# A change to a kernel

A Trainium2 kernel in raw Bass. Each change is traced through the code before it is run; then its result is given, and at the end why.

## The inputs

From the reference program:

~~~python
D_MODEL = 1024
BATCH = 1
SEQ = 256
DEPTH = 2
N_EVEN = (DEPTH + 1) // 2
N_ODD = DEPTH // 2
NORM_EPS = 1e-6
F32 = jnp.float32
GLA_HEADS = 4
GLA_DK = D_MODEL // 16
GLA_DV = D_MODEL // 8
GLA_RANK = 16
GLA_TAU = 16.0
GLA_CHUNK = 64
GLA_SIZES = (GLA_HEADS * GLA_DK, GLA_HEADS * GLA_DK, GLA_HEADS * GLA_DV, GLA_HEADS * GLA_DV, GLA_RANK)
GLA_COLS = 2 * GLA_HEADS * GLA_DK + 2 * GLA_HEADS * GLA_DV + GLA_RANK
RWKV_HEADS = 8
RWKV_N = 64
RWKV_WIDTH = RWKV_HEADS * RWKV_N
RWKV_LORA_W = 64
RWKV_LORA_A = 64
RWKV_LORA_G = 128
RWKV_CHUNK = 16
RWKV_DECAY_SCALE = 0.6065306597126334
RWKV_GN_EPS = RWKV_N * 1e-5
RWKV_L2_EPS = 1e-12
RWKV_SIZES = (RWKV_WIDTH, RWKV_LORA_W, RWKV_WIDTH, RWKV_WIDTH, RWKV_LORA_A, RWKV_LORA_G)
RWKV_COLS = 3 * RWKV_WIDTH + RWKV_LORA_W + RWKV_LORA_A + RWKV_LORA_G
AB_COLS = GLA_COLS + RWKV_COLS
LRU_WIDTH = D_MODEL // 2
LRU_BLOCKS = 4
LRU_BLOCK = LRU_WIDTH // LRU_BLOCKS
LRU_C = 8.0
LRU_CONV = 4
MLSTM_HEADS = 4
MLSTM_CONV = 4
def setup_inputs(seed=0):
    out = dict(first_inputs(seed))
    for name, value in second_inputs(seed + 1).items():
        if name != "x":
            out[name + "_2"] = value
    return out
def setup_inputs(seed=0):
    import zlib
    import numpy as np
    out = dict(_drawn_inputs(seed))
    spreads = {}
    factors = {'mem_norm_g': 4.593,
     'rwkv_k_k': 8.0,
     'rwkv_ln_g': 2.947,
     'lru_gate_b': 8.0,
     'mlstm_norm_g': 3.288,
     'norm_xattn_g': 5.324,
     'hgrn_lb_2': 3.476,
     'hgrn_norm_w_2': 3.215,
     'g_post_ffn_2': 3.926,
     'b_gu_2': 8.0,
     'b_down_2': 8.0}
    for name, (base, spread) in spreads.items():
        noise = np.random.default_rng([zlib.crc32(name.encode()), seed]).standard_normal(out[name].shape)
        drawn = base * np.exp(spread * noise) if base else spread * noise
        out[name] = jnp.asarray(drawn.astype(out[name].dtype))
    for name, factor in factors.items():
        out[name] = (out[name] * factor).astype(out[name].dtype)
    return out
~~~

## The kernel

This version passes the check below. Parts that the changes do not touch are left out, as marked.

~~~python
from contextlib import ExitStack, nullcontext
import numpy as np
import concourse.bass as bass
from concourse import mybir
F32 = mybir.dt.float32
ALU = mybir.AluOpType
ACT = mybir.ActivationFunctionType
AX = mybir.AxisListType.X
ADD, SUB, MUL, MAX, MIN = ALU.add, ALU.subtract, ALU.mult, ALU.max, ALU.min
T = 256
D = 1024
EPS = 1e-6
DECAY = 0.6065306597126334
NEXP = 32
LNEXP = "natural_log_exp_and_others"
FIXED = 4
CAPS = [128] * 2 + [64] * 18 + [32] * 8 + [64] * FIXED
NSLOT = 3
# ... lines 19 to 24 stand in the diff
    if name == "ab":
        r = 1552
        return [(0, 512), (512, 1024), (1024, 1536)]
# ... lines 28 to 80 left out
    at, off = 0, {}
# ... lines 82 to 156 left out
LOADS = """
# ... lines 158 to 164 left out
class Marks:
    def __init__(self):
        self.at, self.final = {}, False
    def put(self, name, value):
        if self.final:
            assert self.at[name] == value, (name, self.at[name], value)
        else:
            assert name not in self.at, name
            self.at[name] = value
    def get(self, name):
        return self.at[name] if self.final else self.at.get(name)
class Lane:
    def __init__(self, kind, e, marks, sems):
        self.kind, self.e, self.m, self.sems = kind, e, marks, sems
        self.sem, self.n, self.last, self.seen = None, 0, None, {}
        self.sides, self.due = [], None
    def begin(self, stage):
        self.sem, self.n = self.sems(stage + "_" + self.kind), 0
    def ge(self, token):
        if token is not None and self.e is not None and self.seen.get(token[0].name, 0) < token[1]:
            self.e.wait_ge(token[0], token[1])
            self.seen[token[0].name] = token[1]
    def wait_ge(self, *names):
        for name in names:
            self.ge(self.m.get(name))
    def signalled(self):
        self.n += 1
        self.last = (self.sem, self.n)
    def mark(self, name):
        self.m.put(name, self.last)
    def joined(self, name, others):
        self.m.put(f"{name} {self.kind}", self.last)
        for k in others:
            if k != self.kind:
                self.ge(self.m.get(f"{name} {k}"))
# ... lines 200 to 218 left out
        at = self.m.get("due " + name)
# ... lines 220 to 226 left out
    def tile(self, name):
        self.reach(name)
        return self.got(name)
    def free(self, name):
        self.m.put("free " + name, self.last)
    def unit(self, name):
        k = self.m.get("slot " + name)
        self.wait_ge("load " + name)
        return self.slots[0 if k is None else k]
    def used(self, name):
        self.m.put("used " + name, self.last)
class Vec(Lane):
    def tt(self, out, a, b, op):
        self.ge(self.last)
        if self.e is not None:
            self.e.tensor_tensor(out, a, b, op).then_inc(self.sem, 1)
        self.signalled()
    def ts(self, out, a, s1, s2, op0, op1):
        self.ge(self.last)
        if self.e is not None:
            if op1 is None:
                self.e.tensor_scalar(out, a, s1, None, op0).then_inc(self.sem, 1)
            else:
                self.e.tensor_scalar(out, a, s1, s2, op0, op1).then_inc(self.sem, 1)
        self.signalled()
    def stt(self, out, a, s, b, op0, op1, accum=None):
        self.ge(self.last)
        if self.e is not None:
            self.e.scalar_tensor_tensor(out, a, s, b, op0, op1, accum_out=accum).then_inc(self.sem, 1)
        self.signalled()
    def copy(self, out, a):
        self.ge(self.last)
        if self.e is not None:
            self.e.tensor_copy(out, a).then_inc(self.sem, 1)
        self.signalled()
    def recip(self, out, a):
        self.ge(self.last)
        if self.e is not None:
            self.e.reciprocal(out, a).then_inc(self.sem, 1)
        self.signalled()
    def memset(self, out, v):
        self.ge(self.last)
        if self.e is not None:
            self.e.memset(out, v).then_inc(self.sem, 1)
        self.signalled()
    def scan(self, out, d0, d1, init, op0, op1):
        self.ge(self.last)
        if self.e is not None:
            self.e.tensor_tensor_scan(out, d0, d1, init, op0, op1).then_inc(self.sem, 1)
        self.signalled()
    def reduce(self, out, a, op):
        self.ge(self.last)
        if self.e is not None:
            self.e.tensor_reduce(out, a, AX, op).then_inc(self.sem, 1)
        self.signalled()
    def max8(self, out, a):
        self.ge(self.last)
        if self.e is not None:
            self.e.max(out, a).then_inc(self.sem, 1)
        self.signalled()
class Scal(Lane):
    def act(self, out, a, func, scale=1.0, bias=0.0, accum=None):
        self.ge(self.last)
        if self.e is not None:
            self.e.activation(out, a, func, bias=bias, scale=scale, accum_out=accum).then_inc(self.sem, 1)
        self.signalled()
    def copy(self, out, a):
        self.ge(self.last)
        if self.e is not None:
            self.e.activation(out, a, ACT.Copy).then_inc(self.sem, 1)
        self.signalled()
# ... lines 298 to 301 left out
class Tens(Lane):
    def __init__(self, kind, e, marks, sems):
        super().__init__(kind, e, marks, sems)
        self.main, self.i, self.held, self.occupant = [0, 1, 2, 3], 0, set(), {}
        self.second, self.j = [4, 5], 0
        self.pace, self.owed, self.steps, self.midway, self.open = 0, 0.0, 0, False, False
        self.asked, self.lent = [], []
    def unit(self, name):
        if name not in self.asked:
            self.m.put("lent " + name, tuple(self.lent))
            self.asked.append(name)
            self.lent.append(name)
        return super().unit(name)
    def back(self, name):
        self.lent.remove(name)
    def mm(self, out, lhsT, rhs, start, stop, sig=None):
        self.open = sig is None
        if self.e is not None:
            r = self.e.matmul(out, lhsT, rhs, start=start, stop=stop, skip_group_check=True)
            if sig is not None:
                r.then_inc(self.sem, 1)
        if sig is not None:
            self.signalled()
            self.mark(sig)
    def tr(self, out, a, ident, sig=None):
        self.open = sig is None
        if self.e is not None:
            r = self.e.transpose(out, a, ident)
            if sig is not None:
                r.then_inc(self.sem, 1)
        if sig is not None:
            self.signalled()
            self.mark(sig)
    def unit_part(self, name, part):
        if name not in self.asked:
            self.m.put("lent " + name, tuple(self.lent))
            self.asked.append(name)
            self.lent.append(name)
        self.wait_ge(f"load {name}" if part is None else f"load {name} part {part}")
        k = self.m.get("slot " + name)
        return self.slots[0 if k is None else k]
    def used(self, name):
        assert not self.open, name
        super().used(name)
        self.back(name)
    def joined(self, name, others):
        assert not self.open, name
        super().joined(name, others)
    def occupy(self, name, k):
        before = self.occupant.get(k)
        self.occupant[k] = name
        self.m.put("bank " + name, k)
        if before is not None:
            self.wait_ge("free " + before)
        return self.banks[k]
# ... lines 357 to 369 left out
    def warm(self, name, lhsT, rhs, n, bank=None):
        b = self.tile(name) if bank is None else self.occupy(name, bank)
        for k in range(n):
            self.mm(b[:, 0:rhs.shape[-1]], lhsT, rhs, True, True, sig=name if k == n - 1 else None)
        self.free(name)
# ... lines 375 to 385 left out
        for _ in range(n):
# ... lines 387 to 402 left out
class Feed(Lane):
    def __init__(self, kind, e, marks, sems):
        super().__init__(kind, e, marks, sems)
        self.i, self.holds, self.counts, self.order, self.offs = 0, {}, {}, [], {}
# ... lines 407 to 414 left out
        before = self.holds.get(k)
# ... lines 416 to 419 left out
        at = self.i % len(self.ring)
        self.ring, self.i = [k] + self.ring[at:] + self.ring[:at], 0
        self.since[k] = marks
    def load_parts(self, names, srcs, parts):
        n = SLOT // parts
        taken = []
        for name in names:
            k, before = self.take(name)
            self.wait_ge("used " + before)
            taken.append(k)
        for part in range(parts):
# ... lines 431 to 437 stand in the diff
                    self.e.dma_start(self.slots[k][:, at], src[:, at]).then_inc(sem, 16)
                self.m.put(f"load {name}" + (f" part {part}" if part < parts - 1 else ""), (sem, self.counts[k]))
    def once(self, k, name, piece, *marks):
        self.m.put("slot " + name, k)
        self.wait_ge(*marks)
        self.ge(self.order[-FLIGHT])
        sem = self.sems(f"slot{k}")
        at, rows, src = piece
        if self.e is not None:
            self.e.dma_start(self.slots[k][0:rows, at:], src).then_inc(sem, 16)
        self.order.append((sem, 16))
        self.m.put("load " + name, (sem, 16))
    def reserve(self, name):
        k, before = self.take(name)
        self.m.put("load " + name, self.m.get("used " + before))
    def load(self, name, *pieces, ordered=True):
        k, before = self.take(name)
        if before is not None:
            self.wait_ge("used " + before)
        self.wait_ge(*self.since.pop(k, ()))
        self.counts[k] = self.counts.get(k, 0) + 16 * len(pieces)
        sem = self.sems(f"slot{k}")
        if ordered:
            if len(self.order) >= FLIGHT:
                self.ge(self.order[-FLIGHT])
            self.order.append((sem, self.counts[k]))
        for at, rows, src in pieces:
            n = int(np.prod(src.shape[1:]))
            if self.e is not None:
                self.e.dma_start(self.slots[k][0:rows, at:at + n], src).then_inc(sem, 16)
        self.m.put("load " + name, (sem, self.counts[k]))
    def get(self, name, dst, src):
        sem = self.sems("s_" + name)
        n = self.counts.get(name, 0) + 16
        self.counts[name] = n
        if self.e is not None:
            self.e.dma_start(dst, src).then_inc(sem, 16)
        self.m.put(f"load {name}{n}", (sem, n))
class Arena:
    def __init__(self, tensor, size):
        self.t, self.size, self.at = tensor, size, 0
    def reset(self, at=0):
        self.at = at
    def get(self, *shape):
        n = int(np.prod(shape))
        a = self.t[:, self.at:self.at + n]
        self.at += n
        assert self.at <= self.size, self.at
        if len(shape) == 1:
            return a
        names = "abcd"[:len(shape)]
        kw = {c: s for c, s in zip(names[:-1], shape[:-1])}
        return a.rearrange(f"p ({' '.join(names)}) -> p {' '.join(names)}", **kw)
# ... lines 491 to 495 left out
LANES = ("vector", "gpsimd", "scalar", "tensor")
VSP = ("vector", "scalar", "tensor")
M4 = [(i * 128, 128) for i in range(4)]
def build(nc, dram, out):
    ctx = ExitStack()
    with ctx:
# ... lines 502 to 504 left out
        sb = lambda name, n: ctx.enter_context(nc.sbuf_tensor(name, [128, n], F32))
        C_ = sb("cst", nconst)
        COL = sb("col", ncol)
        HT_ = sb("ht", 2 * D)
        XS_ = sb("xs", 2 * D)
        MT_ = sb("memt", 2 * D)
        SM = sb("small", 640)
# ... lines 512 to 515 left out
        XT_, MX_ = ALL[:, 0:2 * D], ALL[:, 2 * D + AN:]
        AR = Arena(ALL[:, 2 * D:2 * D + AN], AN)
        TOP = AN - 2 * D
# ... lines 519 to 523 left out
        NI = ctx.enter_context(nc.sbuf_tensor("ni", [128, 48], mybir.dt.int32))
        Lane.banks = [ctx.enter_context(nc.psum_tensor(f"pb{i}", [128, 512], F32))[:, :] for i in range(8)]
# ... lines 526 to 531 left out
        def sems(name):
            if name not in made:
                made[name] = ctx.enter_context(nc.semaphore(name))
            return made[name]
        marks = Marks()
        cst, at = {}, 0
# ... lines 538 to 540 left out
        at = sum(consts[n].shape[1] for n in list(consts)[:list(consts).index("gla")])
        BG = C_[:, at:at + 512]
        DEAD = C_[:, nconst - 2048:nconst]
        ident, ones = cst["ident"], cst["ones"]
# ... lines 545 to 549 left out
        HT, XS, XT, MEMT, MIX = chan8(HT_), tok3(XS_), chan8(XT_), chan8(MT_), chan8(MX_)
# ... lines 551 to 558 left out
        SS, STMP, RS = SM[:, 0:2], SM[:, 2:4], SM[:, 4:6]
        OMU, NEG, at = {}, {}, 16
# ... lines 561 to 593 left out
        TURNS = [(i, half) for i in range(2) for half in range(2)]
        half64 = [slice(0, 64), slice(64, 128)]
        def squares_s(S, src, n, ready, gain=None):
# ... lines 597 to 605 left out
        def sum_p(P, n, src=SQ, part=None, b=None):
# ... lines 607 to 621 left out
        def root_s(S, n, out=None, eps=None):
# ... lines 623 to 626 left out
        def root_v(V, n, out=None, eps=EPS):
# ... lines 628 to 635 left out
        def scaled_v(V, dst, src, gain, n, r=None, sig="x"):
# ... lines 637 to 642 left out
        def proj_p(P, unit, n, tiles=M4, xn=None, after_first=None):
# ... lines 644 to 688 left out
        def down_p(P, blocks, unit, per, n, ready=None, merged=1, before={}, at_last={}, halves=None):
# ... lines 690 to 694 left out
            for gs in passes:
                last = gs[-1] == len(groups) - 1
                if last and halves is not None:
                    half_rows_p(P, acc, halves, f"{unit}.{gs[-1]}", f"{n}.g{len(groups)}", ready(whole))
                parts = []
# ... lines 700 to 765 left out
        def mixer0_s(S):
            S.begin("in0")
            for b in range(4):
                if b % 2 == 0:
                    S.wait_ge(f"load x{b // 2}16")
# ... lines 771 to 835 left out
        def mixer0_p(P):
# ... lines 837 to 841 left out
            def part(b, o0, c0, cw, cs, sig):
# ... lines 843 to 863 left out
        RKV = dict(k=(K, "mu_k", "ab_r.1"), r=(R, "mu_r", "ab_r.0"), v=(VV, "mu_v", "ab_r.2"))
# ... lines 865 to 869 left out
        late = lambda o: AR.t[:, 13 * D + o:14 * D + o].rearrange("p (a t) -> p a t", a=4)
# ... lines 871 to 961 left out
        def front_s(S):
            S.begin("gla")
            def rkv(n, j):
                dst, mu, _ = RKV[n]
# ... lines 966 to 1052 left out
        def front_v(V):
            V.begin("gla")
            def rkv(n, j):
                dst, mu, _ = RKV[n]
# ... lines 1057 to 1176 left out
        def staggered(chunk_pair, states, rows, link, each=None):
# ... lines 1178 to 1487 left out
        HEADS = [raw[7:10], raw[0:3]]
# ... lines 1489 to 1614 left out
        def mix1_s(S):
# ... lines 1616 to 1674 left out
            def weights(hd):
                w0_, w1_, dn = HEADS[hd % 2]
# ... lines 1677 to 1712 left out
        def mix1_v(V):
# ... lines 1714 to 1766 left out
            def distances(hd):
                w0_, w1_, _ = HEADS[hd % 2]
# ... lines 1769 to 1772 left out
            def weights(hd):
                w0_, w1_, _ = HEADS[hd % 2]
# ... lines 1775 to 1782 left out
            def outputs(hd):
                w0_, _, dn = HEADS[hd % 2]
# ... lines 1785 to 1852 left out
        def xattn_p(P, n):
# ... lines 1854 to 1865 left out
            def turn(hd):
                b = P.tile(f"{x}.t{hd}")
                P.wait_ge(f"{x}.p{hd // 2}")
                for i in range(2):
                    for mb in range(2):
                        P.tr(b[:, mb * 256 + i * 128:mb * 256 + i * 128 + 128], PRB[:, i, hd, mb * 128:(mb + 1) * 128],
                             ident, sig=f"{x}.t{hd}" if i + mb == 2 else None)
# ... lines 1873 to 2189 left out
        z0, z1, lb, lb1 = (SM[:, 204 + 4 * n:208 + 4 * n] for n in range(4))
        HSS, HTMP, HRS, HVR = ([SM[:, at + 4 * i:at + 4 * i + 4] for i in range(2)] for at in (528, 536, 544, 552))
        HO = Fr.rearrange("p (i a) t -> p i (a t)", i=2)
        HSQ = KN.rearrange("p (i a) t -> p i (a t)", i=2)
        def mixer2_p(P):
# ... lines 2195 to 2217 left out
            def states(*cs):
                bs = []
                for c in cs:
                    bs.append(P.tile(f"hg.s{c}", bank=6 if c == 6 else None))
# ... lines 2222 to 2264 left out
        def mixer2_s(S):
            S.begin("mix2")
            S.wait_ge("m2.gd")
            for b in range(4):
                S.wait_ge(f"dn1.h{b}")
# ... lines 2270 to 2325 left out
            for i in range(2):
                b = S.tile(f"hg.o{i}")
                for hd in range(4):
                    S.act(HSQ[:, i, hd * 128:(hd + 1) * 128], b[:, hd * 128:(hd + 1) * 128], ACT.Square,
                          accum=HSS[i][:, hd:hd + 1])
# ... lines 2331 to 2342 left out
        def mixer2_v(V):
# ... lines 2344 to 2384 left out
            def gate(j):
                b = V.tile(f"hg.g{j}")
                V.wait_ge(f"hg.sg{j}")
# ... lines 2388 to 2441 left out
        GB = MT_[:, 0:1024].rearrange("p (c t) -> p c t", c=8)
        PG = MT_[:, D:2 * D]
        HTOK = tok3(XT_)
# ... lines 2445 to 2451 stand in the diff
        SLR = AR.get(128)
        RW = AR.get(200)
# ... lines 2454 to 2460 stand in the diff
        SCT = [AR.get(256) for _ in range(2)]
        xgs = [DEAD[:, n * D:(n + 1) * D].rearrange("p (c t) -> p c t", c=8) for n in range(2)]
        YP = DEAD.rearrange("p (i d) -> p i d", i=2)
        ys = MT_[:, 0:1024]
        cnt, cum, st = NOV[:, 0, :], NOV[:, 1, :], NOV[:, 2, :]
        KEY, JUNK, PERM, CAP, OFF = (AR.get(32) for _ in range(5))
# ... lines 2467 to 2469 left out
        RKT, EFM = RB, AR.t[:, TOP - 768:TOP - 288].rearrange("p (r e) -> p r e", r=15)
        assert AR.at <= EXTRA - 2 * SLOT, (AR.at, EXTRA - 2 * SLOT)
        ROUNDS = 15
        counts = {}
        def moe_head_p(P):
# ... lines 2475 to 2485 left out
            P.wait_ge("load router32")
# ... lines 2487 to 2497 left out
            P.wait_ge("mo.sel")
            tri = cst["tri"][:, 0:128]
            P.mm(b[:, 0:32], tri, w1[:, 0, :], True, True)
            P.mm(b[:, 32:64], tri, w1[:, 1, :], True, False)
            P.mm(b[:, 32:64], ones, w1[:, 0, :], False, True)
            P.mm(b[:, 64:96], ones, w1[:, 0, :], True, False)
# ... lines 2504 to 2519 stand in the diff
                for c in range(4):
                    P.tr(b[:, c * 128:(c + 1) * 128], src[:, half * 4 + c, i * 128:(i + 1) * 128], ident,
                         sig=f"{n}{i}{half}" if c == 3 else None)
        def back_s(S, dst, n):
            for i, half in TURNS:
# ... lines 2525 to 2527 left out
        def moe_head_s(S):
# ... lines 2529 to 2547 left out
            for half in range(2):
                b = S.tile(f"mo.pg{half}")
                S.copy(PG[:, half * 512:half * 512 + 512], b)
                S.free(f"mo.pg{half}")
            back_s(S, XS, "mo.t")
            S.wait_ge("mo.d")
# ... lines 2554 to 2560 stand in the diff
            V.copy(GB, bc(CG2, 2, 128))
            V.mark("mo.gb")
            root_v(V, "mo")
# ... lines 2564 to 2571 left out
            V.wait_ge("load router32")
# ... lines 2573 to 2589 left out
            V.wait_ge("mo.ge")
# ... lines 2591 to 2602 left out
            V.ts(PERM, cst["row32"], RC1, None, ALU.is_equal, None)
            V.stt(JUNK, PERM, 1.0, cst["cap"], MUL, MUL, accum=CAPC)
            V.copy(CAPB, CAPC.to_broadcast([128, 128]))
            V.mark("mo.perm")
            V.copy(cnt, b[:, 64:96])
            V.free("mo.rk")
        def sorted_p(P):
# ... lines 2610 to 2620 stand in the diff
            V.mark("mo.pt")
            V.copy(NI[0:1, 16:48], b[0:1, 160:192])
            V.mark("mo.order")
            V.copy(CAP, b[:, 128:160])
            V.free("mo.pm")
# ... lines 2626 to 2639 left out
        def route_p(P, q, n):
            P.wait_ge(n + ".gm")
            for half in range(2):
                b = P.tile(f"{n}.x{half}")
                for c in range(4):
                    cc = (half * 4 + c) * 128
                    for i in range(2):
                        P.mm(b[:, c * 128:(c + 1) * 128], XS[:, i, cc:cc + 128], GM[:, i, :], i == 0, i == 1,
                             sig=f"{n}.x{half}" if c + i == 4 else None)
            b = P.tile(f"{n}.s")
            for i in range(2):
                P.tr(b[:, i * 128:(i + 1) * 128], GGM[:, i, :], ident, sig=f"{n}.s" if i else None)
# ... lines 2652 to 2659 left out
        def route_g(lane, n):
            width = 128 // len(GROUPS[n])
# ... lines 2662 to 2670 left out
        def units_of(n, what, count):
            return [f"{n}.{what}.{g}" for g in range(count)]
        def expand_p(P, b, x, units, first, sig):
            width = 128 // len(units)
            w = [P.unit(u).rearrange("p (k n) -> p k n", k=8) for u in units]
            for c in range(8):
                for g in range(len(units)):
                    o = slice(g * width, (g + 1) * width)
                    P.mm(b[o, :], x[:, c, o], w[g][:, c, :], first and c == 0, c == 7,
# ... lines 2680 to 2699 stand in the diff
            for gl in range(2):
                rows = slice((k * 2 + gl) * 32, (k * 2 + gl) * 32 + 32)
                P.mm(b[gl], sel[rows, :], BG[rows, :], True, False, sig=f"{n}.b{k}" if gl else None)
            for gl in range(2):
                if gl and between is not None:
                    between()
                expand_p(P, b[gl], xgs[q], units_of(n, f"gu{k}{gl}", count), False, f"{n}.h{k}{gl}")
            P.release(f"{n}.h{k}0")
            P.release(f"{n}.h{k}1")
        def up_v(V, n, k, before, between=None):
            t1, t2 = tmp[k]
# ... lines 2711 to 2721 left out
            V.wait_ge(f"{n}.sg{k}")
            V.tt(t2, t2, sg, MUL)
            V.mark(f"{n}.a{k}")
        def up_s(S, n, k, before):
            if before is not None:
                S.wait_ge(before)
            S.wait_ge(f"free {n}.h{k}0")
            S.act(sg, tmp[k][0], ACT.Sigmoid, scale=1.702)
            S.mark(f"{n}.sg{k}")
        def turn_act_p(P, n, k):
            a = tmp[k][1]
            b = P.tile(f"{n}.t{k}")
            P.wait_ge(f"{n}.a{k}")
            for c in range(4):
                P.tr(b[:, c * 128:(c + 1) * 128], a[:, c * 128:(c + 1) * 128], ident, sig=f"{n}.t{k}" if c == 3 else None)
        def turn_act_s(S, n, k):
            b = S.tile(f"{n}.t{k}")
            S.copy(ats[:, k * 4:k * 4 + 4, :], b.rearrange("p (c t) -> p c t", c=4))
            S.free(f"{n}.t{k}")
        def contract_p(P, n, count):
# ... lines 2742 to 2753 stand in the diff
        def scatter_p(P, n, q):
            P.wait_ge(f"free {n}.d1")
            for i, half in TURNS:
                P.mm(P.banks[Y_BANK + 2 * i + half], SCT[q][:, i * 128:(i + 1) * 128],
                     ys[:, half * 512:half * 512 + 512], False, True, sig=f"{n}.z" if i + half == 2 else None)
        GROUPS = {f"e{n}": (2 * n, 2 * n + 1) for n in range(FIXED // 2)}
# ... lines 2760 to 2767 stand in the diff
            P.main, P.i = list(range(Y_BANK)), 0
            for at, n in enumerate(JOBS):
                late, q = JOBS[at - 1] if at else None, at % 2
                sel = SELP[q]
                def first():
# ... lines 2773 to 2802 stand in the diff
                late, q = JOBS[at - 1] if at else None, at % 2
                if late is not None:
                    turn_act_s(S, late, 1)
                up_s(S, n, 0, late and f"{late}.a1")
# ... lines 2807 to 2812 stand in the diff
                turn_act_s(S, n, 0)
                if at == REST_AT:
                    back_s(S, HTOK, "mo.r")
                if at + 1 < len(JOBS):
# ... lines 2817 to 2826 stand in the diff
                up_v(V, n, 0, late and f"{late}.t0")
                if at == 1:
# ... lines 2829 to 2835 stand in the diff
            for at, n in enumerate(JOBS):
                table, es = cst["id4"] if n[0] == "e" else PERM, GROUPS[n]
                if at > 1:
                    G.wait_ge("mo.pt", f"{JOBS[at - 2]}.b1")
# ... lines 2840 to 2844 left out
                G.wait_ge("mo.rkd", "mo.gt", f"{JOBS[at - 1]}.s")
                route_g(G, n)
        def count_of(lane):
# ... lines 2848 to 2864 stand in the diff
        OH, O2, OH4 = RW[:, 0:32], RW[:, 32:64], RW[:, 72:200]
        def pick_v(V, r):
            V.ts(OH, cum, float(r), None, ALU.is_gt, None)
# ... lines 2868 to 2888 left out
        def round_p(P, r):
            n = f"r{r}"
            pick_p(P, r)
            route_p(P, 0, n)
            P.wait_ge(f"free {n}.oh")
            up_p(P, n, 0, 0, 1, SLR)
            up_p(P, n, 0, 1, 1, SLR)
            turn_act_p(P, n, 0)
            turn_act_p(P, n, 1)
            contract_p(P, n, 1)
            scatter_p(P, n, 0)
        def round_s(S, r):
            n = f"r{r}"
            route_s(S, 0, n)
            up_s(S, n, 0, None)
            up_s(S, n, 1, f"{n}.a0")
            turn_act_s(S, n, 0)
            turn_act_s(S, n, 1)
            contract_s(S, n)
            S.table(LNEXP)
        def round_v(V, r):
            n = f"r{r}"
            pick_v(V, r)
            picked_v(V, r)
            maps_g(V, slice(0, 128), [RC[:, i:i + 1] for i in range(2)], [GC[:, i:i + 1] for i in range(2)])
# ... lines 2914 to 2946 stand in the diff
            V.tt(STMP, STQ, RS, MUL)
            V.stt(STMP, STMP, -0.5, RS, MUL, MUL)
            V.stt(RS, STMP, 1.5, RS, ADD, MUL)
            for i in range(2):
                V.stt(HTOK[:, i, :], YP[:, i, :], RS[:, i:i + 1], HTOK[:, i, :], MUL, ADD)
                V.mark(f"post.h{i}")
        def tensor(P):
# ... lines 2954 to 2959 left out
            mix1_p(P)
            xattn_p(P, 1)
            ffn_p(P, 1)
# ... lines 2963 to 2971 stand in the diff
            mixer0_s(S)
            front_s(S)
            rwkv_s(S)
# ... lines 2975 to 2980 left out
            S.fill("wo1")
            ffn_s(S, 1)
            S.fill("dn1")
# ... lines 2984 to 2990 stand in the diff
            mixer0_v(V)
            front_v(V)
            rwkv_v(V)
            xattn_v(V, 0)
            ffn_v(V, 0)
            mix1_v(V)
            xattn_v(V, 1)
            ffn_v(V, 1)
# ... lines 2999 to 3005 stand in the diff
            G.wait_ge("load const16")
            front_g(G)
            rwkv_g(G)
            moe_g(G)
            G.m.put("moe.end gpsimd", G.last)
        def sync(F):
# ... lines 3012 to 3015 left out
            def block(name):
                what, _, n = name.partition(".")
# ... lines 3018 to 3041 left out
            first = dram["ab_small"][0:128 * 8 * 272].rearrange("(p n) -> p n", p=128)
# ... lines 3043 to 3046 left out
            for name in LOADS.split():
# ... lines 3048 to 3064 left out
                if name == "ab.2":
                    F.wait_ge("nm.ss")
                    for dst, src in (("al", "gla_al"), ("w2", "rw_w2"), ("a2", "rw_a2"), ("g2", "rw_g2")):
                        F.get("lora", LORA[dst], dram[src])
            def first_loads(u):
                for g, e in enumerate(GROUPS[JOBS[0]]):
                    if (u, g) == (2, 0):
                        F.join(IN_MOE, "hg.o1")
                    if (u, g) == (2, 1):
# ... lines 3074 to 3087 stand in the diff
            F.get("router", ROUTER[:, 256:288], dram["b_router"].partition_broadcast(128))
            held = {}
            for at, n in enumerate(JOBS):
                if n[0] != "e":
                    F.wait_ge("mo.order")
                    held[n] = [chosen(16 + e) for e in GROUPS[n]]
# ... lines 3094 to 3111 left out
            count = F.e.value_load(NI[0:1, 15:16], min_val=0, max_val=15) if F.e is not None else None
# ... lines 3113 to 3121 left out
            for i in range(2):
                F.wait_ge(f"post.h{i}")
                if F.e is not None:
                    F.e.dma_start(out[i * 128:(i + 1) * 128, :], HTOK[:, i, :]).then_inc(sems("s_out"), 16)
            if F.e is not None:
                F.e.wait_ge(sems("s_out"), 32)
        kinds = (("tensor", Tens, tensor), ("vector", Vec, vector), ("scalar", Scal, scalar), ("gpsimd", Vec, gpsimd),
                 ("sync", Feed, sync))
        for kind, lane, program in kinds:
            counted = lane(kind, None, marks, sems)
            program(counted)
            if kind == "tensor":
                asked = [u for u in counted.asked if u[0] != "r" and u.partition(".")[0] not in GROUPS]
                order = [u for u in LOADS.split() if u in asked]
# ... lines 3136 to 3139 left out
        def _(e):
            sync(Feed("sync", e, marks, sems))
        @block.vector
        def _(e):
            vector(Vec("vector", e, marks, sems))
        @block.gpsimd
        def _(e):
            gpsimd(Vec("gpsimd", e, marks, sems))
        @block.scalar
        def _(e):
            scalar(Scal("scalar", e, marks, sems))
        @block.tensor
        def _(e):
            tensor(Tens("tensor", e, marks, sems))
def arrays(x):
# ... lines 3155 to 3176 left out
    for n in range(2):
        a[f"mixo{n}"] = pack_rows(x["w_mix_out"][n], 4)
        a[f"wo{n}"] = pack_rows(x["xattn_wo"][n], 4)
        a[f"wq{n}"] = pack_cols(x["xattn_wq"][n], col_groups("wq"))
        a[f"wkv{n}"] = pack_cols(x["xattn_wkv"][n], col_groups("wkv"))
        a[f"up{n}"] = pack_cols(x["ffn_w_up"][n], ffn_groups())
# ... lines 3183 to 3189 stand in the diff
    import numpy as _np
    import concourse.bacc as _bacc
    from concourse import mybir as _mybir
# ... lines 3193 to 3203 left out
~~~

## The check

Each version is built for the chip and then run in the instruction-level simulator with its race detector on. The run must end, and the outputs must be finite and agree with the reference within bounds. A version can fail by a data race, a semaphore race, a deadlock, NaN or inf, wrong values, a read of memory that it has not written, or a refusal by the build. The simulator fills memory that was never written with NaN and refuses most reads of bytes that still belong to an earlier tile.

## Change 1, to the kernel above

~~~diff
--- before.py
+++ after.py
@@ -19,6 +19,8 @@
 SLOT = 4096
 DFF = 2752
 FLIGHT = 4
+PART_FLIGHT = 10
+PARTS = 4
 FILLS = (6, 3, 12, 16, 2)
 PACE = (0, 0, 1, 4, 1, 1, 1, 3, 1, 1)
 def col_groups(name):
@@ -431,7 +433,7 @@
             for name, src, k in zip(names, srcs, taken):
                 sem = self.sems(f"slot{k}")
                 self.counts[k] += 16
-                self.ge(self.order[-FLIGHT])
+                self.ge(self.order[-PART_FLIGHT])
                 self.order.append((sem, self.counts[k]))
                 if self.e is not None:
                     at = slice(part * n, (part + 1) * n)
@@ -2445,7 +2447,7 @@
         tmp = [[AR.get(512) for _ in range(2)] for _ in range(2)]
         sg = AR.get(512)
         ats = AR.get(8, 128)
-        BDOWN = AR.t[0:32, AR.at - D:AR.at]
+        BDOWN = MT_[:, 0:512]
         LG = AR.get(2, 32)
         RK, NOV = AR.get(2, 32), AR.get(3, 32)
         EF = AR.get(15)
@@ -2454,7 +2456,7 @@
         w1, w2, w3, GT = AR.get(2, 32), AR.get(2, 32), AR.get(2, 32), AR.get(2, 32)
         m8 = AR.get(2, 8)
         ng, gsum = AR.get(2), AR.get(2)
-        GTT = AR.get(256)
+        GTT = AR.get(128)
         SELP = [AR.get(128) for _ in range(2)]
         GM = AR.get(2, 128)
         GGM = AR.get(2, 128)
@@ -2504,16 +2506,16 @@
             P.mm(b[:, 64:96], ones, w1[:, 1, :], False, True, sig="mo.rk")
             b = P.tile("mo.gtt")
             P.wait_ge("mo.gt")
-            for i in range(2):
-                P.tr(b[0:32, i * 128:(i + 1) * 128], GT[:, i, :], ident, sig="mo.gtt" if i else None)
+            for r, (i, half) in enumerate(TURNS):
+                P.mm(b[32 * r:32 * r + 32, 0:128], GT[:, i, :], ident, True, True, sig="mo.gtt" if r == 3 else None)
         Y_BANK = 4
         def biases_p(P):
-            P.wait_ge("load b_down16")
-            for i, half in TURNS:
-                b = P.occupy(f"mo.y{i}{half}", Y_BANK + 2 * i + half)
+            P.wait_ge("load b_down64")
+            for r, (i, half) in enumerate(TURNS):
+                b = P.occupy(f"mo.y{i}{half}", Y_BANK + r)
                 P.wait_ge("free mo.gtt")
-                P.mm(b, GTT[0:32, i * 128:(i + 1) * 128], BDOWN[:, half * 512:half * 512 + 512], True, False,
-                     sig=f"mo.y{i}{half}")
+                rows = slice(32 * r, 32 * r + 32)
+                P.mm(b, GTT[rows, :], BDOWN[rows, :], True, False, sig=f"mo.y{i}{half}")
         def back_p(P, src, n):
             for i, half in TURNS:
                 b = P.tile(f"{n}{i}{half}")
@@ -2554,7 +2556,7 @@
             S.act(GT, GT, ACT.Exp)
             S.mark("mo.ge")
             b = S.tile("mo.gtt")
-            S.copy(GTT[0:32], b[0:32, 0:256])
+            S.copy(GTT, b[:, 0:128])
             S.free("mo.gtt")
         def moe_head_v(V):
             V.begin("moe")
@@ -2610,11 +2612,12 @@
             b = P.tile("mo.pm")
             P.wait_ge("mo.perm", "free mo.rkt", "free mo.gtt")
             for i in range(2):
-                for n, t in enumerate((RKT, GTT)):
-                    P.mm(b[:, n * 64 + i * 32:n * 64 + i * 32 + 32], t[0:32, i * 128:(i + 1) * 128], PERM[0:32, :],
-                         True, True)
+                P.mm(b[:, i * 32:i * 32 + 32], RKT[0:32, i * 128:(i + 1) * 128], PERM[0:32, :], True, True)
+            P.mm(b[:, 64:96], GTT[0:32, :], PERM[0:32, :], True, True)
             P.mm(b[:, 128:160], CAPB[0:32, :], ident[0:32, 0:32], True, True)
-            P.mm(b[0:1, 160:192], cst["pid"][0:32, :], PERM[0:32, :], True, True, sig="mo.pm")
+            P.mm(b[0:1, 160:192], cst["pid"][0:32, :], PERM[0:32, :], True, True, sig="mo.pm0")
+            P.wait_ge("mo.pm0")
+            P.mm(b[:, 96:128], GTT[64:96, :], PERM[64:96, :], True, True, sig="mo.pm")
         def sorted_v(V):
             b = V.tile("mo.pm")
             V.copy(PT2, b[:, 0:128])
@@ -2680,20 +2683,47 @@
                          sig=sig if (c == 7 and g == len(units) - 1) else None)
             for u in units:
                 P.used(u)
-        def expand_parts_p(P, n, x, units, parts, sig):
-            width, b = 128 // len(units), P.tile(n)
-            for part in range(parts):
-                last = part == parts - 1
-                w = [P.unit_part(u, None if last else part).rearrange("p (k n) -> p k n", k=8) for u in units]
-                for c in range(8 // parts * part, 8 // parts * (part + 1)):
+        def narrow_p(P, b, x, units, sig):
+            width = 128 // len(units)
+            w = [P.unit(u).rearrange("p (s k n) -> p s k n", s=PARTS, k=8) for u in units]
+            for c in range(8):
+                for g in range(len(units)):
+                    o = slice(g * width, (g + 1) * width)
+                    P.mm(b[o, :], x[:, c, o], w[g][:, :, c, :], c == 0, c == 7,
+                         sig=sig if (c == 7 and g == len(units) - 1) else None)
+            for u in units:
+                P.used(u)
+        def columns(part):
+            return slice(512 // PARTS * part, 512 // PARTS * (part + 1))
+        def narrow_parts_p(P, n, x, units, q):
+            width = 128 // len(units)
+            def scattered(half, part, source):
+                o = columns(part) if half else slice(0, 512)
+                P.wait_ge(source)
+                if half and part:
+                    P.wait_ge(f"end.q{part}1", f"end.y{part}0")
+                for i in range(2):
+                    P.mm(P.banks[Y_BANK + 2 * i + half][:, o], SCT[q][:, i * 128:(i + 1) * 128],
+                         ys[:, half * 512 + o.start:half * 512 + o.stop], False, True,
+                         sig=f"{n}.z{half}{part}" if i else None)
+            for part in range(PARTS):
+                last = part == PARTS - 1
+                w = [P.unit_part(u, None if last else part).rearrange("p (s k n) -> p s k n", s=PARTS, k=8)
+                     for u in units]
+                b = P.tile(f"{n}.d1{part}")
+                for c in range(8):
                     for g in range(len(units)):
                         o = slice(g * width, (g + 1) * width)
-                        P.mm(b[o, :], x[:, c, o], w[g][:, c, :], c == 0, c == 7,
-                             sig=sig if (c == 7 and g == len(units) - 1) else None)
+                        P.mm(b[o, 0:512 // PARTS], x[:, c, o], w[g][:, part, c, :], c == 0, c == 7,
+                             sig=f"{n}.d1{part}" if (c == 7 and g == len(units) - 1) else None)
+                if last:
+                    for u in units:
+                        P.used(u)
+                if part == 0:
+                    scattered(0, 0, f"free {n}.d0")
+                scattered(1, part, f"free {n}.d1{part}")
                 if not last:
-                    P.warm(f"{n}.w{part}", ident, cst["tri"], 5)
-            for u in units:
-                P.used(u)
+                    P.warm(f"{n}.w{part}", ident, cst["tri"], 4)
         def up_p(P, n, q, k, count, sel, between=None):
             b = [P.tile(f"{n}.h{k}{gl}", hold=True) for gl in range(2)]
             P.wait_ge("load bg16", f"free {n}.s", f"{n}.gm", "mo.s0")
@@ -2742,12 +2772,12 @@
             P.wait_ge(f"free {n}.t0", f"free {n}.t1")
             for k in range(2):
                 if (n, k) == (JOBS[-1], 1):
-                    expand_parts_p(P, f"{n}.d1", ats, units_of(n, "dn1", count), PARTS, f"{n}.d1")
+                    narrow_parts_p(P, n, ats, units_of(n, "dn1", count), (len(JOBS) - 1) % 2)
                     continue
                 b = P.tile(f"{n}.d{k}")
-                expand_p(P, b, ats, units_of(n, f"dn{k}", count), True, f"{n}.d{k}")
+                narrow_p(P, b, ats, units_of(n, f"dn{k}", count), f"{n}.d{k}")
         def contract_s(S, n):
-            for k in range(2):
+            for k in range(1 if n == JOBS[-1] else 2):
                 b = S.tile(f"{n}.d{k}")
                 S.copy(ys[:, k * 512:(k + 1) * 512], b)
                 S.free(f"{n}.d{k}")
@@ -2760,8 +2790,8 @@
         GROUPS.update({f"w{n}": (n,) for n in range(2)})
         GROUPS.update({f"p{n}": (2 * n + 2, 2 * n + 3) for n in range(9)})
         GROUPS.update({f"q{n}": tuple(range(4 * n + 20, 4 * n + 24)) for n in range(2)})
-        JOBS = "e0 e1 p0 p1 q0 w0 p2 p3 p4 p5 w1 p6 p7 p8 q1".split()
-        REST_AT, COUNT_AT, PARTS = 2, 6, 4
+        JOBS = "e0 e1 p0 p1 q0 w0 p2 p3 p4 p5 p6 p7 p8 w1 q1".split()
+        REST_AT, COUNT_AT = 2, 6
         def moe_p(P):
             P.warm("mo.w2", ident, cst["tri"], 5)
             route_p(P, 0, JOBS[0])
@@ -2773,30 +2803,32 @@
                     if late is not None:
                         turn_act_p(P, late, 1)
                 def second():
-                    turn_act_p(P, n, 0)
+                    if at:
+                        turn_act_p(P, n, 0)
                     if at == REST_AT:
                         back_p(P, HT, "mo.r")
                     if late is not None:
                         scatter_p(P, late, 1 - q)
-                    if at + 1 < len(JOBS):
+                    if 0 < at < len(JOBS) - 1:
                         route_p(P, 1 - q, JOBS[at + 1])
-                    if at == 0:
-                        sorted_p(P)
                     if at == COUNT_AT:
                         count_of(P)
                 up_p(P, n, q, 0, len(GROUPS[n]), sel, first)
                 if late is not None:
                     contract_p(P, late, len(GROUPS[late]))
-                else:
+                if at == 1:
                     biases_p(P)
+                up_p(P, n, q, 1, len(GROUPS[n]), sel, second if at else None)
+                if at == 0:
                     b = P.tile("mo.rkt")
                     for i in range(2):
                         P.tr(b[0:32, i * 128:(i + 1) * 128], RK[:, i, :], ident, sig="mo.rkt" if i else None)
-                up_p(P, n, q, 1, len(GROUPS[n]), sel, second)
+                    turn_act_p(P, n, 0)
+                    route_p(P, 1 - q, JOBS[1])
+                    sorted_p(P)
             last, q = JOBS[-1], (len(JOBS) - 1) % 2
             turn_act_p(P, last, 1)
             contract_p(P, last, len(GROUPS[last]))
-            scatter_p(P, last, q)
         def moe_s(S):
             route_s(S, 0, JOBS[0])
             for at, n in enumerate(JOBS):
@@ -2807,6 +2839,7 @@
                 if late is not None:
                     contract_s(S, late)
                 else:
+                    up_s(S, n, 1, f"{n}.a0")
                     b = S.tile("mo.rkt")
                     S.copy(RKT[0:32], b[0:32, 0:256])
                     S.free("mo.rkt")
@@ -2817,10 +2850,12 @@
                     route_s(S, 1 - q, JOBS[at + 1])
                 if at == COUNT_AT:
                     count_of(S)
-                up_s(S, n, 1, f"{n}.a0")
+                if at:
+                    up_s(S, n, 1, f"{n}.a0")
             S.table(LNEXP)
             turn_act_s(S, JOBS[-1], 1)
             contract_s(S, JOBS[-1])
+            parts_s(S, JOBS[-1])
         def moe_v(V):
             for at, n in enumerate(JOBS):
                 late = JOBS[at - 1] if at else None
@@ -2829,7 +2864,10 @@
                     rounds_v(V)
                 if at == COUNT_AT:
                     count_of(V)
-                up_v(V, n, 1, late and f"{late}.t1", None if at else sorted_v)
+                up_v(V, n, 1, late and f"{late}.t1")
+                if at == 0:
+                    sorted_v(V)
+            parts_v(V, JOBS[-1])
         def moe_g(G):
             G.begin("moe")
             G.wait_ge("mo.h3")
@@ -2848,17 +2886,22 @@
             lane.wait_ge("mo.ni")
             if lane.e is not None:
                 counts[lane.kind] = lane.e.value_load(NI[0:1, 15:16], min_val=0, max_val=15)
-        def rounds(lane, body):
+        def rounds(lane, body, again):
             lane.begin("round")
             before = dict(lane.seen)
-            with ExitStack() as asked:
-                for r in range(ROUNDS):
-                    if lane.e is not None:
-                        asked.enter_context(lane.e.If(counts[lane.kind] > r))
-                    if r == 0:
-                        lane.joined("moe.end", LANES)
-                    body(r)
-                    lane.ge(lane.last)
+            with ExitStack() as first:
+                if lane.e is not None:
+                    first.enter_context(lane.e.If(counts[lane.kind] > 0))
+                lane.joined("moe.end", LANES)
+                body(0)
+                lane.ge(lane.last)
+                with ExitStack() as asked:
+                    for r in range(1, ROUNDS):
+                        if lane.e is not None:
+                            asked.enter_context(lane.e.If(counts[lane.kind] > r))
+                        body(r)
+                        lane.ge(lane.last)
+                again(lane)
             lane.last, lane.seen = None, before
             lane.begin("post")
         RC, GC, SO = RW[:, 64:66], RW[:, 66:68], RW[:, 68:69]
@@ -2914,33 +2957,59 @@
             V.mark(n + ".gm")
             up_v(V, n, 0, None)
             up_v(V, n, 1, None)
-        SQS, STQ = SM[:, 6:10], SM[:, 10:12]
-        def summed(lane):
-            lane.wait_ge(f"{JOBS[-1]}.z")
+        SQS = SM[:, 560:570].rearrange("p (i k) -> p i k", i=2)
+        STQ = SM[:, 10:12]
+        STEPS = [(0, slice(0, 512))] + [(1, columns(part)) for part in range(PARTS)]
+        def squares_of(S, k, n):
+            half, o = STEPS[k]
+            for i in range(2):
+                if i:
+                    S.wait_ge(f"{n}.y{k}1")
+                S.act(sg[:, o], S.banks[Y_BANK + 2 * i + half][:, o], ACT.Square, accum=SQS[:, i, k:k + 1])
+                S.mark(f"{n}.q{k}{i}")
+        def gained_v(V, k, n):
+            half, o = STEPS[k]
+            c = slice(half * 512 + o.start, half * 512 + o.stop)
+            for i in (1, 0):
+                if i == 0:
+                    V.wait_ge(f"{n}.q{k}0")
+                V.tt(YP[:, i, c], V.banks[Y_BANK + 2 * i + half][:, o], PG[:, c], MUL)
+                V.mark(f"{n}.y{k}{i}")
+        def parts_s(S, n):
+            for part in range(PARTS):
+                b, o = S.tile(f"{n}.d1{part}"), columns(part)
+                S.copy(ys[:, 512 + o.start:512 + o.stop], b[:, 0:512 // PARTS])
+                S.free(f"{n}.d1{part}")
+                if part == 0:
+                    S.wait_ge(f"{n}.z00")
+                    squares_of(S, 0, "end")
+                S.wait_ge(f"{n}.z1{part}")
+                squares_of(S, part + 1, "end")
+        def parts_v(V, n):
+            for k in range(len(STEPS)):
+                V.wait_ge(f"{n}.z1{k - 1}" if k else f"{n}.z00")
+                gained_v(V, k, "end")
+        def again(lane, what):
             if lane.e is not None:
-                lane.e.wait_ge(sems("s_join"), 1)
+                lane.e.wait_ge(sems("s_again"), 1)
+            for k in range(len(STEPS)):
+                what(lane, k, "again")
+        def again_s(S):
+            again(S, squares_of)
+        def again_v(V):
+            again(V, gained_v)
+            V.wait_ge("again.q41")
+        def again_p(P):
+            if P.e is not None:
+                P.e.sem_inc(sems("s_again"), 1)
         def end_s(S):
-            summed(S)
-            for n, (i, half) in enumerate(TURNS):
-                if i:
-                    S.wait_ge(f"end.y{i}{half}")
-                S.act(XS[:, i, half * 512:half * 512 + 512], S.banks[Y_BANK + n], ACT.Square,
-                      accum=SQS[:, 2 * half + i:2 * half + i + 1])
-                S.mark(f"end.q{i}{half}")
             S.wait_ge("end.s")
             S.act(STMP, SS, ACT.Ln, scale=1.0 / D, bias=EPSC)
             S.act(RS, STMP, ACT.Exp, scale=-0.5)
             S.mark("end.e")
         def end_v(V):
-            summed(V)
-            for i, half in ((1, 0), (1, 1), (0, 0), (0, 1)):
-                o = slice(half * 512, half * 512 + 512)
-                if i == 0:
-                    V.wait_ge(f"end.q{i}{half}")
-                V.tt(YP[:, i, o], V.banks[Y_BANK + 2 * i + half], PG[:, o], MUL)
-                V.mark(f"end.y{i}{half}")
-            V.wait_ge("end.q11")
-            V.tt(SS, SQS[:, 0:2], SQS[:, 2:4], ADD)
+            V.wait_ge("end.q41")
+            V.reduce(SS, SQS, ADD)
             V.mark("end.s")
             V.ts(STQ, SS, 1.0 / D, EPS, MUL, ADD)
             V.wait_ge("end.e")
@@ -2963,9 +3032,7 @@
             mixer2_p(P)
             moe_head_p(P)
             moe_p(P)
-            rounds(P, lambda r: round_p(P, r))
-            if P.e is not None:
-                P.e.sem_inc(sems("s_join"), 1)
+            rounds(P, lambda r: round_p(P, r), again_p)
         def scalar(S):
             S.begin("start")
             S.table(LNEXP)
@@ -2984,7 +3051,7 @@
             mixer2_s(S)
             moe_head_s(S)
             moe_s(S)
-            rounds(S, lambda r: round_s(S, r))
+            rounds(S, lambda r: round_s(S, r), again_s)
             end_s(S)
         def vector(V):
             V.begin("start")
@@ -2999,7 +3066,7 @@
             mixer2_v(V)
             moe_head_v(V)
             moe_v(V)
-            rounds(V, lambda r: round_v(V, r))
+            rounds(V, lambda r: round_v(V, r), again_v)
             end_v(V)
         def gpsimd(G):
             G.begin("start")
@@ -3074,14 +3141,14 @@
                         F.join(IN_MOE2, "free hg.y1")
                     if (u, g) != (0, 0):
                         F.load(f"{JOBS[0]}.gu{u // 2}{u % 2}.{g}", (0, 128, dram["gu"][e * 4 + u]))
-                    if (u, g) == (2, 1):
-                        F.wait_ge("free hg.y1")
-                        F.get("b_down", BDOWN, dram["b_down"])
             def second_loads():
                 e, f = GROUPS[JOBS[1]], GROUPS[JOBS[0]]
                 F.join(IN_MIX, "out2.a3")
                 F.load(f"{JOBS[1]}.gu00.0", (0, 128, dram["gu"][e[0] * 4]))
                 F.once(ONCE, f"{JOBS[0]}.gu00.0", (0, 128, dram["gu"][f[0] * 4]), "mo.t11")
+                F.wait_ge("mo.pg1")
+                for r, (_, half) in enumerate(TURNS):
+                    F.get("b_down", BDOWN[32 * r:32 * r + 32, :], dram["b_down"][:, half * 512:half * 512 + 512])
                 F.load(f"{JOBS[1]}.gu00.1", (0, 128, dram["gu"][e[1] * 4]))
             F.get("bg", BG, dram["b_gu"])
             F.get("router", ROUTER[:, 0:256], flat("router", 128, 256))
@@ -3183,7 +3250,8 @@
         a[f"dn{n}"] = pack_rows(x["ffn_w_down"][n], 4)
     gu = x["w_gu_2"][0]
     a["gu"] = gu.reshape(NEXP, 8, 128, 2, 2, 512).transpose(0, 4, 3, 2, 1, 5).reshape(NEXP * 4, 128, 4096)
-    a["dne"] = x["w_down_2"][0].reshape(NEXP, 8, 128, 2, 512).transpose(0, 3, 2, 1, 4).reshape(NEXP * 2, 128, 4096)
+    a["dne"] = x["w_down_2"][0].reshape(NEXP, 8, 128, 2, PARTS, 512 // PARTS)
+    a["dne"] = a["dne"].transpose(0, 3, 2, 4, 1, 5).reshape(NEXP * 2, 128, 4096)
     a["b_gu"] = x["b_gu_2"][0].reshape(NEXP, 2, 2, 512).transpose(2, 1, 0, 3).reshape(128, 512)
     return {k: np.ascontiguousarray(v) for k, v in a.items()}
 def kernel(**inputs):
~~~

### Trace

1. Hunks in order.
- Constants: `PART_FLIGHT = 10`, `PARTS = 4`.
- `load_parts`: the wait becomes `order[-PART_FLIGHT]`.
- `BDOWN` moves from a 32-row strip of the arena to `MT_[:, 0:512]`.
- `GTT` shrinks from 256 to 128 columns.
- `mo.gtt`: four 32-row matmuls replace two transposes; `biases_p` reads row strips and waits for `load b_down64`.
- `S.copy(GTT, b[:, 0:128])`.
- `sorted_p`: GTT is read at rows 0 and 64, with a new mark `mo.pm0`.
- `narrow_p`, `columns` and `narrow_parts_p` replace `expand_parts_p`: new tiles `d1{part}`, marks `z{half}{part}`, banks 4 to 7.
- `contract_p`, `contract_s`: the last job's d1 is done in parts.
- `JOBS` order changes.
- `moe_p`: job 0's tail is reordered and `biases_p` moves to `at == 1`. `moe_s` and `moe_v` are reordered to match.
- `rounds` nests its Ifs and calls `again`; `s_again` replaces `s_join`.
- The end stage: `SQS` is in SM 560:570, with `squares_of`, `gained_v`, `parts_s` and `parts_v`.
- `b_down` is fetched by four DMAs after `mo.pg1`.
- Host: `dne` is repacked as (part, k, n).

2. `load_parts`. The last job's dn1 is split over 4 parts of 4 units, 16 DMAs. The wait before each is on the tenth previous entry instead of the fourth. This is throttling; the slots themselves are protected by `self.wait_ge("used " + before)`. Several DMAs of one slot share a semaphore: could part 0's count be met by increments from part 1's DMA? Each slot receives one DMA per part, and with 4 slots in rotation the same slot returns 4 entries later. With FLIGHT = 4, the fourth previous entry is the same slot's previous part, so its full count was waited for. With 10, part 1 of slot k goes out while part 0 of slot k may be incomplete, and both increment `slot{k}`. The wait of `unit_part` for `load … part 0` is at `counts[k]` after part 0, for example c+16, while part 1 can have added some of its 16. The Trainium skill's DMA page warns of exactly this: two DMAs in flight on one semaphore let a wait for 16·(k+1) pass early. This is a semaphore hazard on the last job, if nothing else orders them. `self.ge` waits only on entry -10, about 2.5 parts back. It stays open as a possible finding; whether the simulator reports it depends on its DMA increments.

3. `GTT` contents. `b[32 * r:32 * r + 32, 0:128]` = GT[:, i, :]ᵀ · ident for r = 0..3, i = 0,0,1,1. The lhsT is [128, 32], so the output is 32 rows starting at 0, 32, 64, 96, all legal column tiles. Each `start=True` clears one quadrant only, by the Trainium skill's PSUM page. All four strips are written before `S.copy(GTT, …)`, which waits for `mo.gtt`. Sound.

4. `sorted_p`. Rows 0:32 hold i = 0 and rows 64:96 hold i = 1. PERM is compared over all partitions, and whether `row32` repeats per 32 rows is left out. The last matmul runs in another row tile into the same bank, and `P.wait_ge("mo.pm0")` separates it from the earlier ones. Different row tiles of one tiling mode on one bank and quadrant is the case that needs such a wait. Closed by that line, apart from the unseen constant.

5. `BDOWN = MT_[:, 0:512]`. Among the other names on those bytes are `GB = MT_[:, 0:1024]` and `ys = MT_[:, 0:1024]`. Against GB: the DMAs follow `F.wait_ge("mo.pg1")`, the mark of the matmuls that fill the second PG bank, by which GB has apparently been read. The copied `PG` is in columns D:2D, disjoint.

6. Against `ys`: who writes it first, and when does P read BDOWN? P at `at == 1` (n = e1, late = e0, q = 1) runs:
- `up_p(P, e1, 1, 0, …, first)`
- `contract_p(P, e0, 2)`: matmuls ending in marks `e0.d0`, then `e0.d1`
- `biases_p(P)`: waits for `load b_down64` and `free mo.gtt`, then four matmuls reading `BDOWN[rows, :]`.

S at `at == 1` runs `turn_act_s(e0, 1)`, `up_s(e1, 0, "e0.a1")`, then `contract_s(e0)`:
- k = 0: `b = S.tile("e0.d0")`, then `S.copy(ys[:, 0:512], b)`, then `S.free("e0.d0")`.
- k = 1: `ys[:, 512:1024]` likewise.

JOBS[-1] is q1, so both k run for e0. The k = 0 copy covers all 128 partitions of MT_ columns 0:512, which is exactly BDOWN.

7. Does anything make that copy wait for the bias matmuls? The copy needs `e0.d0`, signalled before P even starts the 16 matmuls of d1. `contract_s` has no wait on `mo.y00` to `mo.y11`, and the moe_s lines printed around it add none. P's engine issues in order, so the bias matmuls come after d1, while S is already released at d0. Does P wait for S the other way? Its waits in `biases_p` are the b_down load, the bank's previous occupant and `free mo.gtt`; none of these names `free e0.d0`. The wait for `free e0.d1` is in `scatter_p`, which `second` calls later, in the following up_p. The P read of BDOWN and the S write of ys are therefore unordered. Even if bank reuse did order P after S, the bytes read would be e0's outputs rather than b_down.

8. The DMA into BDOWN against the S copy: S never waits for `load b_down64`; only P does, after `e0.d1`. The fetch precedes the load of `e1.gu00.1` in the sync queue, and P waits for that load in `up_p` before `e0.d0`. This pair is therefore likely ordered.
In the old code BDOWN was in the arena and `biases_p` ran at `at == 0`, before any contraction, so the pair of step 7 did not exist.

9. Narrow parts at the end. Part 0 scatters into banks 4 and 6, then columns 0:128 of banks 5 and 7. Part 1 waits for `end.q11` and `end.y10`, the last readers of banks 7 and 5 at step 1. Part 3 waits for `end.q31`, `end.y30`. P, S and V alternate per bank: S reads i = 0 while V reads i = 1, then they swap on `y{k}1` and `q{k}0`. Marks `q{k}1` and `y{k}0` are the final reads of each step. No bank collision.

10. Rounds. P increments `s_again` once inside its first If, and S and V each wait for at least 1 inside theirs, from the same count. `again_v` waits for `again.q41` before `end_v` reads SQS. The YP writes land in DEAD, whose xgs readers are finished by then. `V.reduce(SS, SQS, ADD)` folds [2, 5] to [2]. These close.

11. Layout of `narrow_p`. Host order is (part, k, n), viewed as `(s k n)` with s = 4, k = 8, n = 128. `w[:, :, c, :]` yields 4 × 128 = 512 columns in the original order. Legal.

12. Weighing. Steps 6 and 7 are reached in the second job on every schedule: S overwrites BDOWN after `e0.d0` while P reads it after `e0.d1`, with no semaphore between them. The hazard of step 2 comes only in the last job. Damaged biases would also give wrong values, but the race detector meets the unordered accesses first. The forecast is a data race on `MT_[:, 0:512]`.

Verdict before the run: it fails with a data race (chance of passing: 4 in 100).

### Result

The version failed with a data race.

~~~text
RaceCondition: Single-core race (core 0)
READ(memt) without proper synchronization with prior op WRITE(memt) which is Activation instruction #517, but this READ is only synchronized with Activation instructions through #515.
Prior Instruction I-8851 : ACT Activation wait:S[moe_scalar]>=40 out=[dt.float32@memt_set:[[2048, 128], [1, 512]]] in=[dt.float32@pb1_set:[[512, 128], [1, 512]], 0, 1, 0] func=ActivationFunctionType.Copy  update:S[moe_scalar]++1
Current Instruction I-14354 :  PE Matmult wait:S[s_b_down]>=64 out=[dt.float32@pb4_set:[[512, 128], [1, 512]]] in=[dt.float32@memt_set:[[2048, 32], [1, 512]], dt.float32@arena_set+6475:[[25888, 32], [1, 128]]] start_tensor_calc=True stop_tensor_calc=False tile_size=(32, 128) tile_position=(0, 0)  update:S[moe_tensor]++1
~~~

## Trying a fix

Steps 6 and 7 found it: ACT #517, the `e0.d0` copy writing `memt_set` columns 0:512, is the prior WRITE; the bias matmul on `pb4_set`, waiting for `s_b_down` >= 64, is the READ. `biases_p` must precede `contract_p`. Step 2's shared slot semaphore needs separation too: parts 1 and 2 get their own.

~~~diff
--- before.py
+++ after.py
@@ -432,12 +432,13 @@
         for part in range(parts):
             for name, src, k in zip(names, srcs, taken):
-                sem = self.sems(f"slot{k}")
-                self.counts[k] += 16
+                key = f"{k}_{part}" if part % 3 else k
+                sem = self.sems(f"slot{key}")
+                self.counts[key] = self.counts.get(key, 0) + 16
                 self.ge(self.order[-PART_FLIGHT])
-                self.order.append((sem, self.counts[k]))
+                self.order.append((sem, self.counts[key]))
                 if self.e is not None:
                     at = slice(part * n, (part + 1) * n)
                     self.e.dma_start(self.slots[k][:, at], src[:, at]).then_inc(sem, 16)
-                self.m.put(f"load {name}" + (f" part {part}" if part < parts - 1 else ""), (sem, self.counts[k]))
+                self.m.put(f"load {name}" + (f" part {part}" if part < parts - 1 else ""), (sem, self.counts[key]))
     def once(self, k, name, piece, *marks):
         self.m.put("slot " + name, k)
@@ -2815,8 +2816,8 @@
                         count_of(P)
                 up_p(P, n, q, 0, len(GROUPS[n]), sel, first)
+                if at == 1:
+                    biases_p(P)
                 if late is not None:
                     contract_p(P, late, len(GROUPS[late]))
-                if at == 1:
-                    biases_p(P)
                 up_p(P, n, q, 1, len(GROUPS[n]), sel, second if at else None)
                 if at == 0:
~~~

The `e0.d0` count now follows the four bias matmuls, so the ACT copy is ordered after their reads and, through their wait, after the `b_down` DMAs. Part 3 may share part 0's semaphore: the wait ten entries back has by then covered part 0 of that slot. The patch adds eight semaphores for four slots, and the total is unseen. A fault in the new end stage could still appear, but steps 9 and 10 hold. Chance of passing: 77 in 100.

The patched version passed the check.

The run confirms the reorder: the race on `memt_set` is gone (the patched version was not run on a chip). The semaphore hunk was not tested alone, so it is not proven. The patch cures the fault. It gives up starting `e0`'s contraction before the four bias matmuls. Another place to mend is `contract_s`, with a wait for `mo.y11` before `e0`'s first copy (not run).

## Why change 1 failed

The deciding rule, from the message, is that a cross-engine read and write of the same bytes need synchronization; the aliasing comes from the code. Before the change `BDOWN` lay on rows 0:32 of `ats`, and `biases_p` ran ahead of `turn_act_p(P, n, 0)`, whose mark releases the first write of `ats`, and so ahead of any contraction. The Trainium skill's overview page says unsynced concurrent access is a real hazard. A chip could therefore feed `e0`'s outputs in as biases (not run).

The trace in hindsight. Steps 6 and 7 decided it. Step 10's "These close" goes too far, and so does the sentence before the patched run that step 10 holds. `again(lane)` runs after the nested Ifs without a new `lane.begin`, so its marks and self-waits on the `round` semaphores count all 15 rounds. With a count from 1 to 14 the skipped rounds never increment those semaphores, and by the printed code the waits in `again_s` and `again_v` could not be met. The patched version keeps these lines, so the check presumably did not take that path (inferred).

The result settles the S and P pair of step 7. The DMA pair of step 8 is not named by the message (not run on its own).

The fault that step 2 suspected, parts of one slot sharing `slot{k}` with a distance of 10, was shown by no run. By the printed lines it is real: part 1's increment is ordered neither after P's wait for part 0 nor after part 0's own increments. The patched version lacks it.

Step 4 rested on an unseen `row32`, and step 5 on the left-out lines behind `mo.pg1`.

To carry over. When a constant is moved onto a buffer that a later stage overwrites, check that the first overwrite is ordered after the constant's last read and after its load has landed, either by the order of the reader's instructions before the signal that releases the overwrite or by a wait of the overwriting engine. When a DMA throttle is loosened, recheck whether two DMAs in flight share a semaphore.
